# A change to a kernel

A Trainium2 kernel in raw Bass. Each change is traced through the code before it is run; then its result is given, and at the end why.

## The inputs

From the reference program:

~~~python
D_MODEL = 1024
BATCH = 1
SEQ = 1024
DEPTH = 2
N_A = DEPTH // 2
N_B = DEPTH - N_A
N_HEADS = 16
HEAD_DIM = D_MODEL // N_HEADS
CONV_WIDTH = 3
D_FF = ((8 * D_MODEL // 3 + 255) // 256) * 256
DILATED_GROUPS = ((128, 1), (512, 4), (2048, 16))
BLOCK = 128
EPS = 1e-6
kernel_name = "yoco_shortconv_dilated_alibi_trunk"
_drawn_inputs = setup_inputs
def setup_inputs(seed: int = 0) -> dict:
    key = jax.random.key(seed)
    ks = jax.random.split(key, 12)
    f32 = jnp.float32
    nrm = lambda k, shape, fan_in: jax.random.normal(k, shape, f32) * (fan_in ** -0.5)
    return {
        "x": jax.random.normal(ks[0], (BATCH, SEQ, D_MODEL), f32),
        "norm_g": 1.0 + 0.05 * jax.random.normal(ks[1], (DEPTH, 4, D_MODEL), f32),
        "conv_in_w": nrm(ks[2], (N_A, D_MODEL, 3 * D_MODEL), D_MODEL),
        "conv_w": nrm(ks[3], (N_A, CONV_WIDTH, D_MODEL), CONV_WIDTH),
        "conv_out_w": nrm(ks[4], (N_A, D_MODEL, D_MODEL), D_MODEL),
        "kv_norm_g": 1.0 + 0.05 * jax.random.normal(ks[5], (D_MODEL,), f32),
        "kv_w": nrm(ks[6], (D_MODEL, 2 * D_MODEL), D_MODEL),
        "q_w": nrm(ks[7], (N_B, D_MODEL, D_MODEL), D_MODEL),
        "o_w": nrm(ks[8], (N_B, D_MODEL, D_MODEL), D_MODEL),
        "ffn_in_w": nrm(ks[9], (DEPTH, D_MODEL, 2 * D_FF), D_MODEL),
        "ffn_out_w": nrm(ks[10], (DEPTH, D_FF, D_MODEL), D_FF),
    }
def setup_inputs(seed=0):
    import zlib
    import numpy as np
    out = dict(_drawn_inputs(seed))
    spreads = {}
    factors = {}
    for name, (base, spread) in spreads.items():
        noise = np.random.default_rng([zlib.crc32(name.encode()), seed]).standard_normal(out[name].shape)
        drawn = base * np.exp(spread * noise) if base else spread * noise
        out[name] = __import__('jax').numpy.asarray(drawn.astype(out[name].dtype))
    for name, factor in factors.items():
        out[name] = (out[name] * factor).astype(out[name].dtype)
    return out
~~~

## The kernel

This version passes the check below. Parts that the changes do not touch are left out, as marked.

~~~python
from contextlib import ExitStack
import numpy as np
import concourse.bass as bass
from concourse import mybir
F32 = mybir.dt.float32
F32R = mybir.dt.float32r
BF16 = mybir.dt.bfloat16
F16 = mybir.dt.float16
I32 = mybir.dt.int32
ALU = mybir.AluOpType
ACT = mybir.ActivationFunctionType
P = 128
HALF = 512
EPS = 1e-6
MASKED = 1e30
DILATED_GROUPS = ((128, 1), (512, 4), (2048, 16))
RAW_RING = 2
SPLIT_RING = 3
CREDIT = 16
PHASES = ("norm0", "conv_in", "conv_out", "norm1", "ffn0", "norm2",
          "attn", "oturn", "oproj", "norm3", "ffn1", "norm4")
class Signal:
    def __init__(self, sem, per_phase):
        self.sem = sem
        self.start = {}
        total = CREDIT
        for ph in PHASES:
            self.start[ph] = total
            total += per_phase.get(ph, 0)
    def at(self, phase, count):
        return self.sem, count + self.start[phase]
def trunk(nc, x, norm_g, conv_in_w, conv_w, conv_out_w, kv_norm_g, kv_w, q_w, o_w,
          ffn_in_w, ffn_out_w, out):
    _, SEQ, D = x.shape
    TT = SEQ // P
    KT = D // P
    DFF = ffn_out_w.shape[1]
    FT = DFF // P
    GROUPS = FT // 2
    HD = 64
    PAIRS = D // P
    STEPS = 2 * TT
    CHUNK = KT * P
# ... lines 44 to 52 left out
    CHUNKS = total
    with ExitStack() as ctx:
        sem = lambda name: ctx.enter_context(nc.semaphore(name))
        def place(names):
            made = {}
            with ExitStack() as scope:
                for name, shape, dt in names:
                    made[name] = scope.enter_context(nc.sbuf_tensor(name, [P, *shape], dt))
            return made
        keep = lambda name, shape, dt=F32: ctx.enter_context(nc.sbuf_tensor(name, [P, *shape], dt))
# ... lines 63 to 65 left out
        resid = keep("resid", [TT, D])
        raw = keep("raw", [RAW_RING, CHUNK])
        w_hi = keep("w_hi", [SPLIT_RING, CHUNK], F32R)
        w_lo = keep("w_lo", [SPLIT_RING, CHUNK], F32R)
        ident = keep("ident", [P])
        neg_half = keep("neg_half", [1])
        taps = keep("taps", [3, KT])
        gains = keep("gains", [3 * PAIRS + 2, KT])
        square0 = keep("square0", [TT])
# ... lines 75 to 84 left out
        rden = keep("rden", [2])
# ... lines 86 to 90 left out
                     ("acc", [TT, D], F32), ("hid_hi", [2, SEQ], F32R), ("hid_lo", [2, SEQ], F32R),
                     ("hid", [2, HALF], F32), ("silu_gate", [2, HALF], F32)])
        dist_i = place([("dist_i", [SEQ], I32)])["dist_i"]
        att = place([("pt_hi", [2, SEQ], F32R), ("pt_lo", [2, SEQ], F32R),
                     ("q_hi", [SEQ], F32R), ("q_lo", [SEQ], F32R),
                     ("k_hi", [2, SEQ], F32R), ("k_lo", [2, SEQ], F32R),
                     ("v_split", [2, TT, 2, P], F32R),
                     ("dist", [SEQ], F16), ("neg_log", [SEQ], F32), ("bias", [SEQ], F32),
                     ("scores", [2, SEQ], F32), ("v_t", [HALF], F32), ("o_parts", [2, P], F32)])
        c_gate, u, y, y_hi, y_lo = (conv[n] for n in ("c_gate", "u", "y", "y_hi", "y_lo"))
        junk, xn, g_post, g_pre, acc = (ffn[n] for n in ("junk", "xn", "g_post", "g_pre", "acc"))
        hid_hi, hid_lo, hid, silu_gate = (ffn[n] for n in ("hid_hi", "hid_lo", "hid", "silu_gate"))
        psum = ctx.enter_context(nc.psum_tensor("banks", [P, 8, HALF], F32))
        bank = lambda b: psum[:, b, :]
        two_banks = lambda b: psum[:, b:b + 2, :].rearrange("p a c -> p (a c)")
        x_spill = nc.dram_tensor("x_spill", (TT, P, D), F32, kind="Internal").ap()
# ... lines 107 to 111 left out
        spilled, x_back, stored = sem("spilled"), sem("x_back"), sem("stored")
        def signal(name, **per_phase):
            return Signal(sem(name), per_phase)
# ... lines 115 to 124 left out
        s_done = signal("s_done", attn=STEPS * PAIRS)
        p_turned = signal("p_turned", attn=STEPS * PAIRS)
        pv_done = signal("pv_done", attn=STEPS * PAIRS)
        hi_ready = signal("hi_ready", **chunks)
        c_done = signal("c_done", conv_in=2 * KT)
        yh_done = signal("yh_done", conv_in=2 * KT)
        mix_scaled = signal("mix_scaled", norm1=TT, norm3=TT)
# ... lines 132 to 135 left out
        silu_done = signal("silu_done", ffn0=2 * FT, ffn1=2 * FT)
        hh_done = signal("hh_done", ffn0=2 * FT, ffn1=2 * FT)
        k_hi_done = signal("k_hi_done", attn=2 * PAIRS)
        q_hi_done = signal("q_hi_done", attn=2 * PAIRS)
        v_done = signal("v_done", attn=2 * PAIRS)
        vv_hi = signal("vv_hi", attn=2 * PAIRS)
        exp_done = signal("exp_done", attn=STEPS * PAIRS)
        ph_done = signal("ph_done", attn=STEPS * PAIRS)
        o_done = signal("o_done", attn=STEPS * PAIRS)
        lo_ready = signal("lo_ready", **chunks)
        u_done = signal("u_done", conv_in=2 * KT)
        mix_done = signal("mix_done", conv_out=2 * TT, oproj=2 * TT)
# ... lines 148 to 163 left out
        max_done = signal("max_done", attn=STEPS * PAIRS)
        pl_done = signal("pl_done", attn=STEPS * PAIRS)
        rden_done = signal("rden_done", attn=STEPS * PAIRS)
        setup_step = signal("setup_step", norm0=3)
        gain_step = signal("gain_step", norm2=4)
        dist_ready = signal("dist_ready", attn=1)
        mean0_done = signal("mean0_done", conv_out=TT, oproj=TT)
# ... lines 171 to 173 left out
        mean2_done = signal("mean2_done", **with_pre)
        rstd2_done = signal("rstd2_done", **with_pre)
        acc_zero = signal("acc_zero", ffn0=1, ffn1=1)
        w_scaled = signal("w_scaled", attn=chunks["attn"] + 2)
        o_ready = signal("o_ready", attn=STEPS * PAIRS)
        def grant(eng, *signals):
            for s in signals:
                eng.sem_inc(s.sem, CREDIT)
        tile_of = lambda a, t: a[:, :, t * P:(t + 1) * P]
        by_tile = lambda a: a.rearrange("p (k c) -> p k c", c=P)
        def mixed(ph, t):
            return tile_of(mix_conv, t) if ph == "norm1" else by_tile(acc[:, t, :])
        LEFT = 3
        left = lambda a: a[:, 0:LEFT, :]
        right = lambda a: a[:, LEFT:, :]
        def row(g):
            return g.partition_broadcast(P)
        def turn_bank(ph, t):
            if ph == "oturn":
                return 4 if t == TT - 2 else 6
            if ph == "norm2":
                return 2 * (t % 2)
            return 2 * (t % 2) + 4 * (t // (TT // 2))
        LAG = {"norm0": (0, 0, 0, 2), "norm1": (1, 2, 3, 5), "norm2": (1, 2, 3, 5),
               "norm3": (1, 2, 3, 5), "norm4": (1, 0, 0, 0)}
        AFTER = {"norm1": "conv_out", "norm2": "ffn0", "norm3": "oproj", "norm4": "ffn1"}
        OF_MIXER = ("norm1", "norm3")
        def a_slot(n):
            return n % SPLIT_RING
        block = ctx.enter_context(nc.Block())
        RUN = 3
        PER_HALF = 3 * KT
        RUNS = 6 * PER_HALF // RUN
# ... lines 207 to 210 left out
        SCORE, PROB, OUT, VTURN, PROJ = 0, 2, 4, 5, 6
        @block.sync
        def _(sp):
            def column_chunk(w, col):
                return w.rearrange("(k p) n -> p k n", p=P)[:, :, bass.ds(col, P)]
            def load(n, src):
                fixed, moving = n
                s = fixed % RAW_RING
                sp.wait_ge(lo_ready.sem, moving + (fixed - RAW_RING + 1 + CREDIT))
                if not isinstance(moving, int):
                    sp.sem_inc(held_sp, 1)
                sp.dma_start(raw[:, s, :].rearrange("p (k c) -> p k c", c=src.shape[-1])
                             if len(src.shape) == 3 else raw[:, s, :], src).then_inc(raw_in[s], 16)
            def load_two_row_blocks(ph, w):
                for c in range(KT):
                    half, q = c // (KT // 2), c % (KT // 2)
                    load((chunk0[ph] + c, 0),
                         w.rearrange("(k p) n -> p k n", p=P)[:, 2 * q:2 * q + 2,
                                                             half * HALF:(half + 1) * HALF])
# ... lines 230 to 248 left out
                def load_x(t):
                    sp.dma_start(resid[:, t, :], x[0, t * P:(t + 1) * P, :]).then_inc(x_in[t], 16)
                def load_conv_in(pos, g):
                    f, part = pos // 3, (1, 2, 0)[pos % 3]
                    load((pos, g * 6), column_chunk(conv_in_w[0], g * (2 * P) + (part * D + f * P)))
# ... lines 254 to 283 left out
            for t in range(TT):
                sp.wait_ge(*x_new.at("norm4", t + 1))
                sp.dma_start(out[0, t * P:(t + 1) * P, :], resid[:, t, :]).then_inc(stored, 16)
            sp.wait_ge(stored, 16 * TT)
        @block.tensor
        def _(pe):
            grant(pe, half_done, chunk_done, tok_done, xt_turned, v_turned, s_done, p_turned,
                  pv_done)
            def weights(n, ph, moving=0):
                pe.wait_ge(*lo_ready.at(ph, moving + n))
            def half_product(slot, out_bank, h, hook=None):
                passes = [(w, a, k) for w, a in ((w_hi, x_hi), (w_hi, x_lo), (w_lo, x_hi))
                          for k in range(KT)]
                for i, (w, a, k) in enumerate(passes):
                    mm = pe.matmul(bank(out_bank), w[:, slot, k * P:(k + 1) * P],
                                   a[:, k, h * HALF:(h + 1) * HALF],
                                   start=(i == 0), stop=(i == len(passes) - 1))
                    if i == len(passes) - 1:
                        mm.then_inc((chunk_done if h else half_done).sem, 1)
                    if hook:
                        hook()
            def feature_product(slot, banks, free):
                for h in range(2):
                    free(h)
                    half_product(slot, banks + h, h)
# ... lines 309 to 312 left out
                def turn_between():
                    count[0] += 1
                    if count[0] % (3 * KT * 2 // (TT // 2)) == 0:
                        turn(norm_ph, TT // 2 - 1 + count[0] // (3 * KT * 2 // (TT // 2)))
# ... lines 317 to 321 left out
            def turn_tile(ph, t, src):
                pe.wait_ge(*xl_ready.at(ph, t if ph == "oturn" and t < TT - 2 else t - 1))
                b = turn_bank(ph, t)
                for k in range(KT):
                    mm = pe.transpose(psum[:, b + k // 4, (k % 4) * P:(k % 4 + 1) * P],
                                      src[:, k * P:(k + 1) * P], ident[:])
                mm.then_inc(xt_turned.sem, 1)
            def turn(ph, t):
                pe.wait_ge(*xn_ready.at(ph, t + 1))
                if ph in OF_MIXER:
                    pe.wait_ge(*mix_done.at(AFTER[ph], TT + turn_bank(ph, t) + 2))
                turn_tile(ph, t, xn[:, t % 2, :])
            def turn_output(t):
                done = TT if t >= TT - 2 else t + 1
                pe.wait_ge(*o_ready.at("attn", STEPS * PAIRS - TT + done))
                turn_tile("oturn", t, resid[:, t, :])
            def token_product(ph, a_hi, a_lo):
                for c in range(KT):
                    half, q = c // (KT // 2), c % (KT // 2)
                    last = q == KT // 2 - 1
                    weights(c + 1, ph)
                    slot = a_slot(chunk0[ph] + c)
                    for t in range(TT):
                        if ph == "oproj" and c == 0:
                            if t in (1, 2):
                                turn_output(TT - 3 + t)
                            pe.wait_ge(*xl_ready.at("oturn", t + 1 if t < TT // 2 else TT))
                        if half and q == 0:
                            pe.wait_ge(*mix_done.at(ph, t + 1))
                        passes = [(a, w, k) for a, w in ((a_hi, w_hi), (a_hi, w_lo), (a_lo, w_hi))
                                  for k in range(2)]
                        for i, (a, w, k) in enumerate(passes):
                            mm = pe.matmul(bank(t), a[:, 2 * q + k, t * P:(t + 1) * P],
                                           w[:, slot, k * HALF:(k + 1) * HALF],
                                           start=(q == 0 and i == 0),
                                           stop=(last and i == len(passes) - 1))
                        if t == TT - 1:
                            mm.then_inc(chunk_done.sem, 1)
                        elif last:
                            mm.then_inc(tok_done.sem, 1)
            pe.wait_ge(*setup_step.at("norm0", 3))
            for t in range(TT // 2):
                turn("norm0", t)
            def conv_in_product(g, pos):
                f = pos // 3
                weights(pos + 1, "conv_in", g * 6)
                def free(h):
                    if pos % 3 == 0:
                        pe.wait_ge(*u_done.at("conv_in", g * 4 + (2 * f - 1 + h)))
                    elif pos % 3 == 1:
                        pe.wait_ge(*ymul_done.at("conv_in", g * 4 + (2 * f - 1 + h)))
                    else:
                        pe.wait_ge(*c_done.at("conv_in", g * 4 + (2 * f + 1 + h)))
                feature_product(a_slot(pos), 2 * (pos % 2), free)
# ... lines 376 to 385 left out
            def ffn_layer(ph, norm_ph):
                base = chunk0[ph]
                def in_product(n, moving, j, part, tiles):
                    weights(n - base + 1, ph, moving)
                    def free(h):
                        pe.wait_ge(*(hid_done if part else silu_done).at(ph, tiles + (2 * j - 1 + h)))
                    feature_product(a_slot(n), 2 * part, free)
                def out_product(n, moving, g, turning=False):
# ... lines 394 to 444 left out
            def turn_values(r, h):
                moving, fixed = r
                before = moving * 2 + (2 * fixed + h)
                pe.wait_ge(*v_done.at("attn", before + 1))
                pe.wait_ge(*vv_lo.at("attn", before))
                for j in range(4):
                    mm = pe.transpose(psum[:, VTURN, j * P:(j + 1) * P],
                                      att["v_t"][:, j * P:(j + 1) * P], ident[:])
                mm.then_inc(v_turned.sem, 1)
            def attend(a, after):
                moving, fixed = a
                parity = fixed % 2
                steps = moving * STEPS + fixed * STEPS
                nxt = (moving, fixed + 1)
                def scores(s):
                    pair, s_in = fixed + s // STEPS, s % STEPS
                    e, i = s_in // TT, s_in % TT
                    rows = slice(HD * e, HD * e + HD)
                    n_keys = (i + 1) * P
                    pe.wait_ge(*max_done.at("attn", steps + s))
                    halves = moving * 2 + (2 * pair + 1 + i // 4)
                    pe.wait_ge(*q_lo_done.at("attn", halves))
                    for lo in range(0, n_keys, HALF):
                        hi = min(lo + HALF, n_keys)
                        passes = (("q_hi", "k_hi"), ("q_hi", "k_lo"), ("q_lo", "k_hi"))
                        for n, (q, k) in enumerate(passes):
                            mm = pe.matmul(psum[:, SCORE + lo // HALF, 0:hi - lo],
                                           att[q][rows, i * P:(i + 1) * P],
                                           att[k][rows, pair % 2, lo:hi],
                                           start=(n == 0), stop=(n == 2))
                    mm.then_inc(s_done.sem, 1)
                def turn_probs(s):
                    i = s % TT
                    pe.wait_ge(*exp_done.at("attn", steps + (s + 1)))
                    pe.wait_ge(*pl_done.at("attn", steps + s))
                    for j in range(i + 1):
                        mm = pe.transpose(psum[:, PROB + j // 4, (j % 4) * P:(j % 4 + 1) * P],
                                          att["scores"][:, s % 2, j * P:(j + 1) * P], ident[:])
                    mm.then_inc(p_turned.sem, 1)
                def outputs(s):
                    e, i = s // TT, s % TT
                    pe.wait_ge(*pl_done.at("attn", steps + (s + 1)))
                    pe.wait_ge(*vv_lo.at("attn", moving * 2 + (2 * fixed + 1 + i // 4)))
                    pe.wait_ge(*o_done.at("attn", steps + s))
                    for n in range(2 * (i + 1)):
                        j = n % (i + 1)
                        p = att["pt_hi" if n <= i else "pt_lo"]
                        mm = pe.matmul(psum[:, OUT, 0:P], p[:, s % 2, j * P:(j + 1) * P],
                                       att["v_split"][:, parity, j, e, :],
                                       start=(n == 0), stop=(n == 2 * i + 1))
                    mm.then_inc(pv_done.sem, 1)
                for s in range(STEPS):
                    runs = slots[s] if after else 0
                    first = ends[s] - slots[s] * RUN
                    def fill(r0, r1):
                        for i in range(first + r0 * RUN, first + r1 * RUN):
                            project(nxt, i)
                    third = (runs + 2) // 3
                    if s + 1 < STEPS or after:
                        scores(s + 1)
                    fill(0, min(third, runs))
                    turn_probs(s)
                    fill(min(third, runs), min(2 * third, runs))
                    if s >= 1:
                        outputs(s - 1)
                    if after and s in (ends_in[2] + 2, ends_in[3] + 2):
                        turn_values(nxt, 0 if s == ends_in[2] + 2 else 1)
                    fill(min(2 * third, runs), runs)
                    if not after and s >= TT + 3:
                        turn_output(s - TT - 3)
                outputs(STEPS - 1)
                if not after:
                    turn_output(TT - 3)
            pe.wait_ge(*xl_ready.at("norm2", TT // 2))
            for i in range(RUNS * RUN):
                if i and i % (PER_HALF // 4) == 0 and i <= PER_HALF:
                    turn("norm2", TT // 2 - 1 + i // (PER_HALF // 4))
# ... lines 522 to 527 left out
            for n, (q, k) in enumerate((("q_hi", "k_hi"), ("q_hi", "k_lo"), ("q_lo", "k_hi"))):
                mm = pe.matmul(psum[:, SCORE, 0:P], att[q][0:HD, 0:P], att[k][0:HD, 0, 0:P],
                               start=(n == 0), stop=(n == 2))
            mm.then_inc(s_done.sem, 1)
            with pe.Fori(0, PAIRS // 2 - 1) as g:
                for pp in range(2):
# ... lines 534 to 540 left out
        @block.scalar
        def _(act):
            grant(act, hi_ready, c_done, yh_done, sq0_done, mix_scaled, sq1_done, sq2_done, xh_ready,
                  silu_done, hh_done, k_hi_done, q_hi_done, v_done, vv_hi, exp_done, ph_done, o_done)
            def prepare(n, moving=0):
                if n >= CHUNKS:
                    return
                s = n % RAW_RING
                if chunk0["attn"] <= n < chunk0["oproj"] + 2:
                    act.wait_ge(w_scaled.sem, moving + (n - chunk0["attn"] + 1
                                                        + w_scaled.start["attn"]))
                elif isinstance(moving, int):
                    act.wait_ge(raw_in[s], 16 * (n // RAW_RING + 1))
                else:
                    act.wait_ge(raw_in[s], moving * (16 // RAW_RING) + 16 * (n // RAW_RING + 1))
                act.wait_ge(chunk_done.sem, moving + (n - SPLIT_RING + 1 + CREDIT))
                act.copy(w_hi[:, n % SPLIT_RING, :], raw[:, s, :]).then_inc(hi_ready.sem, 1)
            def product(ph, h, a_count, n_count):
                if h == 0:
                    act.wait_ge(*half_done.at(ph, a_count))
                else:
                    act.wait_ge(*chunk_done.at(ph, n_count))
            def high_part(ph, t):
                act.wait_ge(*xt_turned.at(ph, t + 1))
                act.copy(tile_of(x_hi, t), by_tile(two_banks(turn_bank(ph, t)))) \
                    .then_inc(xh_ready.sem, 1)
            last_square = []
            def square(src, sums, done, ph):
                if last_square:
                    act.wait_ge(*last_square[-1])
                junk_out = junk[:, 0:src.shape[-1]] if len(src.shape) == 2 else by_tile(junk[:])
                act.activation(junk_out, src, ACT.Square, accum_out=sums).then_inc(done.sem, 1)
            def norm(ph, late=CHUNKS):
                post, pre = ph != "norm0", ph != "norm4"
# ... lines 575 to 612 left out
            def token_product(ph):
                for c in range(KT):
                    prepare(chunk0[ph] + c + 2)
                    if c == KT // 2:
                        act.wait_ge(*chunk_done.at(ph, c + 1))
                        layer = 0 if ph == "conv_out" else 1
                        act.dma_start(g_pre[:], row(norm_g[layer, 2])).then_inc(pre_in, 16)
                    if c != KT // 2 - 1:
                        continue
                    for t in range(TT):
                        if t < TT - 1:
                            act.wait_ge(*tok_done.at(ph, t + 1))
                        else:
                            act.wait_ge(*chunk_done.at(ph, c + 1))
                        square(bank(t), square0[:, t:t + 1], sq0_done, ph)
                        last_square.append(sq0_done.at(ph, t + 1))
# ... lines 629 to 649 left out
                def silu(n, moving, j, tiles):
                    for h in range(2):
                        product(ph, h, tiles + (2 * j + 1), moving + (n + 1))
                        act.wait_ge(*hid_done.at(ph, tiles + (2 * j - 1 + h)))
                        act.activation(silu_gate[:, h, :], bank(h), ACT.Silu) \
                            .then_inc(silu_done.sem, 1)
                def hidden_high(j, tiles):
                    for h in range(2):
                        act.wait_ge(*hid_done.at(ph, tiles + (2 * j + 1 + h)))
                        act.copy(hid_hi[:, j, h * HALF:(h + 1) * HALF], hid[:, h, :]) \
                            .then_inc(hh_done.sem, 1)
# ... lines 661 to 683 left out
            norm("norm2", chunk0["attn"] + 1)
            act.dma_start(x_spill.rearrange("t p d -> p t d"), resid[:]).then_inc(spilled, 16)
            def project(r, j):
                moving, fixed = r
# ... lines 688 to 691 left out
                if part == 0:
                    act.copy(att["k_hi"][:, fixed % 2, cols], bank(PROJ + h)) \
                        .then_inc(k_hi_done.sem, 1)
                elif part == 1:
                    act.wait_ge(*v_turned.at("attn", moving * 2 + (2 * fixed + h)))
                    act.copy(att["v_t"][:], bank(PROJ + h)).then_inc(v_done.sem, 1)
                else:
                    act.wait_ge(*s_done.at("attn", moving * STEPS
                                           + (fixed * STEPS - (1 - h) * TT // 2)))
                    act.activation(att["q_hi"][:, cols], bank(PROJ + h), ACT.Copy,
                                   scale=-float(HD) ** -0.5).then_inc(q_hi_done.sem, 1)
            def values_high(r, h):
                moving, fixed = r
                act.wait_ge(*v_turned.at("attn", moving * 2 + (2 * fixed + h + 1)))
                act.copy(att["v_split"][:, fixed % 2, 4 * h:4 * h + 4, :, 0:HD],
                         bank(VTURN).rearrange("p (j e d) -> p j e d", e=2, d=HD)) \
                    .then_inc(vv_hi.sem, 1)
            def attend(a, after):
                moving, fixed = a
# ... lines 711 to 714 left out
                def probs_high(s):
                    n = (s % TT + 1) * P
                    act.wait_ge(*p_turned.at("attn", steps + (s + 1)))
                    act.wait_ge(*pv_done.at("attn", steps + (s - 1)))
                    act.copy(att["pt_hi"][:, s % 2, 0:n], two_banks(PROB)[:, 0:n]) \
                        .then_inc(ph_done.sem, 1)
                def outputs(s):
                    act.wait_ge(*pv_done.at("attn", steps + (s + 1)))
                    act.wait_ge(*rden_done.at("attn", steps + (s + 1)))
                    act.wait_ge(*o_ready.at("attn", steps + (s - 1)))
                    act.activation(att["o_parts"][:, s % 2, :], psum[:, OUT, 0:P],
                                   ACT.Copy, scale=rden[:, s % 2:s % 2 + 1]) \
                        .then_inc(o_done.sem, 1)
                for s in range(STEPS):
                    if not after and s >= TT + 4:
                        high_part("oturn", s - TT - 4)
                    probs_high(s)
                    if s + 1 < STEPS or after:
                        exponentials(steps, s + 1)
                    if s >= 1:
                        outputs(s - 1)
                    if not after:
                        continue
                    for c, step in enumerate((1, ends_in[1] + 1, ends_in[3] + 1)):
# ... lines 739 to 743 left out
                    for h in range(2):
                        if s == ends_in[2 + h] + 3:
                            values_high(nxt, h)
                outputs(STEPS - 1)
                if not after:
                    for t in range(TT - 4, TT):
                        high_part("oturn", t)
            def exponentials(steps, s):
                n = (s % TT + 1) * P
                act.wait_ge(*max_done.at("attn", steps + (s + 1)))
                act.wait_ge(*rden_done.at("attn", steps + (s - 1)))
                act.activation(att["scores"][:, s % 2, 0:n], att["scores"][:, s % 2, 0:n],
                               ACT.Exp, bias=neg_max[:, s % 2:s % 2 + 1], scale=-1.0,
                               accum_out=den[:, s % 2:s % 2 + 1]).then_inc(exp_done.sem, 1)
            prepare(chunk0["attn"] + 2)
            for j in range(6):
# ... lines 760 to 770 left out
            act.wait_ge(*xl_ready.at("oturn", TT))
            act.wait_ge(spilled, 16)
            act.dma_start(resid[:], x_spill.rearrange("t p d -> p t d")).then_inc(x_back, 16)
            act.dma_start(g_post[:], row(norm_g[1, 1])).then_inc(post_in, 16)
            token_product("oproj")
# ... lines 776 to 779 left out
        def _(dve):
# ... lines 781 to 785 left out
            def prepare(n, moving=0):
                if n >= CHUNKS:
                    return
                dve.wait_ge(hi_ready.sem, moving + (n + 1 + CREDIT))
                dve.tensor_tensor(w_lo[:, n % SPLIT_RING, :], raw[:, n % RAW_RING, :],
                                  f32(w_hi[:, n % SPLIT_RING, :]), ALU.subtract) \
                   .then_inc(lo_ready.sem, 1)
            def product(ph, h, a_count, n_count):
                if h == 0:
                    dve.wait_ge(*half_done.at(ph, a_count))
                else:
                    dve.wait_ge(*chunk_done.at(ph, n_count))
            def low_part(ph, t):
                dve.wait_ge(*xh_ready.at(ph, t + 1))
                dve.tensor_tensor(tile_of(x_lo, t), by_tile(two_banks(turn_bank(ph, t))),
                                  f32(tile_of(x_hi, t)), ALU.subtract).then_inc(xl_ready.sem, 1)
            posts = {"norm1": 1, "norm2": 2, "norm3": 3, "norm4": 4}
            pres = {"norm0": 1, "norm1": 2, "norm3": 3}
            def take_output(ph, half, t):
                if half:
                    dve.wait_ge(*sq1_done.at({"conv_out": "norm1", "oproj": "norm3"}[ph], t + 1))
                else:
                    dve.wait_ge(*sq0_done.at(ph, t + 1))
                if ph == "conv_out":
                    dst = mix_conv[:, 4 * half:4 * half + 4, t * P:(t + 1) * P]
                else:
                    dst = by_tile(acc[:, t, half * HALF:(half + 1) * HALF])
                dve.tensor_tensor(dst, by_tile(bank(t)),
                                  by_tile(g_post[:, half * HALF:(half + 1) * HALF]),
                                  ALU.mult).then_inc(mix_done.sem, 1)
            def add_output(ph, o, chunks_done, g):
                t, h = o // 2, o % 2
                if o < 2 * TT - 1:
                    dve.wait_ge(*tok_done.at(ph, g * (2 * TT - 1) + (o + 1)))
                else:
                    dve.wait_ge(*chunk_done.at(ph, chunks_done))
                dve.wait_ge(*add_done.at(ph, g * (2 * TT) + (o - 2 * TT + 1)))
                a = acc[:, t, h * HALF:(h + 1) * HALF]
                dve.tensor_tensor(a, a, bank(4 + o % 4), ALU.add).then_inc(add_done.sem, 1)
# ... lines 825 to 873 left out
            def token_product(ph):
                for c in range(KT):
                    prepare(chunk0[ph] + c + 2)
                    if c == KT // 2 - 1:
                        dve.wait_ge(post_in, 16 * (1 if ph == "conv_out" else 3))
                        for t in range(TT):
                            take_output(ph, 0, t)
# ... lines 881 to 927 left out
                def hidden(n, moving, j, tiles):
                    for h in range(2):
                        product(ph, h, tiles + (2 * j + 2), moving + (n + 1))
                        dve.wait_ge(*silu_done.at(ph, tiles + (2 * j + 1 + h)))
                        dve.wait_ge(*hl_done.at(ph, tiles + (2 * j - 1 + h)))
                        dve.tensor_tensor(hid[:, h, :], silu_gate[:, h, :], bank(2 + h),
                                          ALU.mult).then_inc(hid_done.sem, 1)
                def hidden_low(j, tiles):
                    for h in range(2):
                        cols = slice(h * HALF, (h + 1) * HALF)
                        dve.wait_ge(*hh_done.at(ph, tiles + (2 * j + 1 + h)))
                        dve.tensor_tensor(hid_lo[:, j, cols], hid[:, h, :],
                                          f32(hid_hi[:, j, cols]), ALU.subtract) \
                           .then_inc(hl_done.sem, 1)
# ... lines 942 to 968 left out
                def table(ins):
                    ins.then_inc(table_step.sem, 1)
                    done[0] += 1
                    dve.wait_ge(*table_step.at("attn", done[0] - 1))
# ... lines 973 to 1014 left out
            def values_low(r, h):
                moving, fixed = r
                dve.wait_ge(*vv_hi.at("attn", moving * 2 + (2 * fixed + h + 1)))
                v = att["v_split"][:, fixed % 2, 4 * h:4 * h + 4]
                dve.tensor_tensor(v[:, :, :, HD:P],
                                  bank(VTURN).rearrange("p (j e d) -> p j e d", e=2, d=HD),
                                  f32(v[:, :, :, 0:HD]), ALU.subtract).then_inc(vv_lo.sem, 1)
            def head_bias(moving, fixed, e):
                dve.wait_ge(*slope_ready.at("attn", moving + (fixed + 1)))
                dve.scalar_tensor_tensor(out=bias, in0=dist, scalar=slope[:, e:e + 1],
                                         in1=neg_log, op0=ALU.mult, op1=ALU.add) \
                   .then_inc(bias_ready.sem, 1)
                dve.wait_ge(*bias_ready.at("attn", moving * 2 + (2 * fixed + e + 1)))
                if e:
                    dve.tensor_scalar(slope[:], slope[:], 0.5, None, ALU.mult) \
                       .then_inc(slope_ready.sem, 1)
            def negated_scores(steps, s):
                n = (s % TT + 1) * P
                dve.wait_ge(*s_done.at("attn", steps + (s + 1)))
                dve.wait_ge(*p_turned.at("attn", steps + (s - 1)))
                dve.sem_inc(held, 1)
                dve.tensor_tensor_reduce(
                    out=att["scores"][:, s % 2, 0:n], in0=two_banks(SCORE)[:, 0:n],
                    in1=att["bias"][:, SEQ - n:SEQ], scale=1.0, scalar=3e38,
                    op0=ALU.add, op1=ALU.min,
                    accum_out=neg_max[:, s % 2:s % 2 + 1]).then_inc(max_done.sem, 1)
            def attend(a, after):
# ... lines 1042 to 1046 left out
                def probs_low(s):
                    n = (s % TT + 1) * P
                    dve.wait_ge(*ph_done.at("attn", steps + (s + 1)))
                    dve.tensor_tensor(att["pt_lo"][:, s % 2, 0:n], two_banks(PROB)[:, 0:n],
                                      f32(att["pt_hi"][:, s % 2, 0:n]), ALU.subtract) \
                       .then_inc(pl_done.sem, 1)
                def invert(s):
                    dve.wait_ge(*exp_done.at("attn", steps + (s + 1)))
                    dve.wait_ge(*o_done.at("attn", steps + (s - 1)))
                    dve.reciprocal(rden[:, s % 2:s % 2 + 1], den[:, s % 2:s % 2 + 1]) \
                       .then_inc(rden_done.sem, 1)
                for s in range(STEPS):
                    if s + 1 == TT or s + 1 == STEPS and after:
                        dve.wait_ge(*max_done.at("attn", steps + (s + 1)))
                        head_bias(moving, fixed + (s + 1) // STEPS, (s + 1) // TT % 2)
                    if s + 1 < STEPS or after:
# ... lines 1063 to 1100 left out
        @block.gpsimd
        def _(pool):
            grant(pool, setup_step, gain_step, dist_ready, mean0_done, mean1_done, rstd1_done, x_new,
                  mean2_done, rstd2_done, acc_zero, w_scaled, o_ready)
            step = [0]
            def setup(ins):
                ins.then_inc(setup_step.sem, 1)
                step[0] += 1
                pool.wait_ge(*setup_step.at("norm0", step[0]))
            setup(pool.memset(neg_half[:], -0.5))
            setup(pool.memset(ident[:], 0.0))
            setup(pool.affine_select(out=ident[:], in_=ident[:], compare_op=ALU.not_equal, fill=1.0,
                                     base=0, pattern=[[-1, P]], channel_multiplier=1))
            def inverse_root(sums, means, out_, t, before, mean_sig, rstd_sig, ph):
                pool.wait_ge(*before.at(ph, t + 1))
                pool.tensor_scalar(means[:, t:t + 1], sums[:, t:t + 1], 1.0 / D, EPS,
                                   ALU.mult, ALU.add).then_inc(mean_sig.sem, 1)
                root(means, out_, t, mean_sig, rstd_sig, ph)
            def root(means, out_, t, mean_sig, rstd_sig, ph):
                pool.wait_ge(*mean_sig.at(ph, t + 1))
                pool.tensor_tensor(out_[:, t:t + 1], means[:, t:t + 1], neg_half[:], ALU.pow) \
                    .then_inc(rstd_sig.sem, 1)
            def first_means(ph):
                for t in range(TT):
                    pool.wait_ge(*sq0_done.at(ph, t + 1))
                    pool.tensor_scalar(mean0[:, t:t + 1], square0[:, t:t + 1], 1.0 / D, EPS,
                                       ALU.mult, ALU.add).then_inc(mean0_done.sem, 1)
            def norm(ph):
                post, pre = ph != "norm0", ph != "norm4"
# ... lines 1130 to 1132 left out
                for i in range(TT + max(lag1, lag2)):
# ... lines 1134 to 1145 left out
                    if post and 0 <= t < TT:
# ... lines 1147 to 1149 left out
                        x_tile = part(by_tile(resid[:, t, :]))
                        pool.tensor_tensor(x_tile, x_tile, m, ALU.add).then_inc(x_new.sem, 1)
                    t = i - lag2
                    if pre and 0 <= t < TT:
                        inverse_root(square2, mean2, rstd2, t, sq2_done, mean2_done, rstd2_done, ph)
            def zero_acc(ph, before, before_ph):
                pool.wait_ge(*before.at(before_ph, TT))
                pool.memset(acc[:], 0.0).then_inc(acc_zero.sem, 1)
# ... lines 1158 to 1162 left out
            def scale_chunk(c, moving=0):
                n = chunk0["attn"] + c
                s = n % RAW_RING
                if isinstance(moving, int):
                    pool.wait_ge(raw_in[s], 16 * (n // RAW_RING + 1))
                    gain = gains[:, c, :]
                else:
                    pool.wait_ge(raw_in[s], moving * (16 // RAW_RING) + 16 * (n // RAW_RING + 1))
                    gain = gains[:, bass.ds(moving + c, 1), :].rearrange("p a k -> p (a k)")
                w = by_tile(raw[:, s, :])
                pool.tensor_tensor(w, w, gain.unsqueeze(2).broadcast_to([P, KT, P]), ALU.mult) \
                    .then_inc(w_scaled.sem, 1)
            pool.wait_ge(consts_in, 16 * 5)
            pool.memset(gains[:, 3 * PAIRS:, :], 1.0).then_inc(gain_step.sem, 1)
# ... lines 1177 to 1189 left out
            def attend(a, after):
                moving, fixed = a
                for s in range(STEPS):
                    if after:
                        for c, step in enumerate((0, ends_in[1], ends_in[3])):
                            if s == step:
                                scale_chunk(3 * (fixed + 1) + 2 + c,
                                            moving if isinstance(moving, int) else moving * 3)
                    e, i = s // TT, s % TT
                    pool.wait_ge(*o_done.at("attn", moving * STEPS + (fixed * STEPS + s + 1)))
                    if s == 0:
                        pool.wait_ge(spilled, 16)
                    o = att["o_parts"][:, s % 2, :]
                    pool.tensor_tensor(resid[:, i, bass.ds(moving * P + (fixed * P + e * HD), HD)],
                                       o[:, 0:HD], o[:, HD:P], ALU.add).then_inc(o_ready.sem, 1)
            for c in (2, 3, 4):
                scale_chunk(c)
            with pool.Fori(0, PAIRS // 2 - 1) as g:
# ... lines 1208 to 1215 left out
_INS = ("x", "norm_g", "conv_in_w", "conv_w", "conv_out_w", "kv_norm_g", "kv_w", "q_w", "o_w",
        "ffn_in_w", "ffn_out_w")
def kernel(**inputs):
# ... lines 1219 to 1222 left out
    for name in _INS:
        a = np.ascontiguousarray(inputs[name])
        arrays[f"in_{name}"] = a
        args.append(nc.dram_tensor(f"in_{name}", a.shape, mybir.dt.from_np(a.dtype),
                                   kind="ExternalInput").ap())
    shape = tuple(inputs["x"].shape)
    result = nc.dram_tensor("result", shape, F32, kind="ExternalOutput").ap()
# ... lines 1230 to 1233 left out
~~~

## The check

Each version is built for the chip and then run in the instruction-level simulator with its race detector on. The run must end, and the outputs must be finite and agree with the reference within bounds. A version can fail by a data race, a semaphore race, a deadlock, NaN or inf, wrong values, a read of memory that it has not written, or a refusal by the build. The simulator fills memory that was never written with NaN and refuses most reads of bytes that still belong to an earlier tile.

## Change 1, to the kernel above

~~~diff
--- before.py
+++ after.py
@@ -68,6 +68,7 @@
         w_hi = keep("w_hi", [SPLIT_RING, CHUNK], F32R)
         w_lo = keep("w_lo", [SPLIT_RING, CHUNK], F32R)
         ident = keep("ident", [P])
+        fold = keep("fold", [HD])
         neg_half = keep("neg_half", [1])
         taps = keep("taps", [3, KT])
         gains = keep("gains", [3 * PAIRS + 2, KT])
@@ -91,12 +92,12 @@
                      ("acc", [TT, D], F32), ("hid_hi", [2, SEQ], F32R), ("hid_lo", [2, SEQ], F32R),
                      ("hid", [2, HALF], F32), ("silu_gate", [2, HALF], F32)])
         dist_i = place([("dist_i", [SEQ], I32)])["dist_i"]
-        att = place([("pt_hi", [2, SEQ], F32R), ("pt_lo", [2, SEQ], F32R),
+        att = place([("pt", [2, 2, SEQ], F32R),
                      ("q_hi", [SEQ], F32R), ("q_lo", [SEQ], F32R),
                      ("k_hi", [2, SEQ], F32R), ("k_lo", [2, SEQ], F32R),
                      ("v_split", [2, TT, 2, P], F32R),
                      ("dist", [SEQ], F16), ("neg_log", [SEQ], F32), ("bias", [SEQ], F32),
-                     ("scores", [2, SEQ], F32), ("v_t", [HALF], F32), ("o_parts", [2, P], F32)])
+                     ("scores", [2, SEQ], F32), ("v_t", [HALF], F32), ("o_parts", [2 * P], F32)])
         c_gate, u, y, y_hi, y_lo = (conv[n] for n in ("c_gate", "u", "y", "y_hi", "y_lo"))
         junk, xn, g_post, g_pre, acc = (ffn[n] for n in ("junk", "xn", "g_post", "g_pre", "acc"))
         hid_hi, hid_lo, hid, silu_gate = (ffn[n] for n in ("hid_hi", "hid_lo", "hid", "silu_gate"))
@@ -125,6 +126,7 @@
         s_done = signal("s_done", attn=STEPS * PAIRS)
         p_turned = signal("p_turned", attn=STEPS * PAIRS)
         pv_done = signal("pv_done", attn=STEPS * PAIRS)
+        o_folded = signal("o_folded", attn=STEPS * PAIRS)
         hi_ready = signal("hi_ready", **chunks)
         c_done = signal("c_done", conv_in=2 * KT)
         yh_done = signal("yh_done", conv_in=2 * KT)
@@ -141,6 +143,7 @@
         vv_hi = signal("vv_hi", attn=2 * PAIRS)
         exp_done = signal("exp_done", attn=STEPS * PAIRS)
         ph_done = signal("ph_done", attn=STEPS * PAIRS)
+        parts_done = signal("parts_done", attn=STEPS * PAIRS)
         o_done = signal("o_done", attn=STEPS * PAIRS)
         lo_ready = signal("lo_ready", **chunks)
         u_done = signal("u_done", conv_in=2 * KT)
@@ -164,7 +167,7 @@
         max_done = signal("max_done", attn=STEPS * PAIRS)
         pl_done = signal("pl_done", attn=STEPS * PAIRS)
         rden_done = signal("rden_done", attn=STEPS * PAIRS)
-        setup_step = signal("setup_step", norm0=3)
+        setup_step = signal("setup_step", norm0=4)
         gain_step = signal("gain_step", norm2=4)
         dist_ready = signal("dist_ready", attn=1)
         mean0_done = signal("mean0_done", conv_out=TT, oproj=TT)
@@ -175,7 +178,6 @@
         rstd2_done = signal("rstd2_done", **with_pre)
         acc_zero = signal("acc_zero", ffn0=1, ffn1=1)
         w_scaled = signal("w_scaled", attn=chunks["attn"] + 2)
-        o_ready = signal("o_ready", attn=STEPS * PAIRS)
         def grant(eng, *signals):
             for s in signals:
                 eng.sem_inc(s.sem, CREDIT)
@@ -288,7 +290,7 @@
         @block.tensor
         def _(pe):
             grant(pe, half_done, chunk_done, tok_done, xt_turned, v_turned, s_done, p_turned,
-                  pv_done)
+                  pv_done, o_folded)
             def weights(n, ph, moving=0):
                 pe.wait_ge(*lo_ready.at(ph, moving + n))
             def half_product(slot, out_bank, h, hook=None):
@@ -333,7 +335,7 @@
                 turn_tile(ph, t, xn[:, t % 2, :])
             def turn_output(t):
                 done = TT if t >= TT - 2 else t + 1
-                pe.wait_ge(*o_ready.at("attn", STEPS * PAIRS - TT + done))
+                pe.wait_ge(*o_done.at("attn", STEPS * PAIRS - TT + done))
                 turn_tile("oturn", t, resid[:, t, :])
             def token_product(ph, a_hi, a_lo):
                 for c in range(KT):
@@ -359,7 +361,7 @@
                             mm.then_inc(chunk_done.sem, 1)
                         elif last:
                             mm.then_inc(tok_done.sem, 1)
-            pe.wait_ge(*setup_step.at("norm0", 3))
+            pe.wait_ge(*setup_step.at("norm0", 4))
             for t in range(TT // 2):
                 turn("norm0", t)
             def conv_in_product(g, pos):
@@ -486,13 +488,18 @@
                     pe.wait_ge(*pl_done.at("attn", steps + (s + 1)))
                     pe.wait_ge(*vv_lo.at("attn", moving * 2 + (2 * fixed + 1 + i // 4)))
                     pe.wait_ge(*o_done.at("attn", steps + s))
-                    for n in range(2 * (i + 1)):
-                        j = n % (i + 1)
-                        p = att["pt_hi" if n <= i else "pt_lo"]
-                        mm = pe.matmul(psum[:, OUT, 0:P], p[:, s % 2, j * P:(j + 1) * P],
+                    for j in range(i + 1):
+                        mm = pe.matmul(psum[:, OUT, 0:2 * P].rearrange("p (n q) -> p n q", n=2),
                                        att["v_split"][:, parity, j, e, :],
-                                       start=(n == 0), stop=(n == 2 * i + 1))
+                                       att["pt"][:, s % 2, :, j * P:(j + 1) * P],
+                                       start=(j == 0), stop=(j == i))
                     mm.then_inc(pv_done.sem, 1)
+                def fold_output(s):
+                    pe.wait_ge(*parts_done.at("attn", steps + (s + 1)))
+                    for n in range(2):
+                        mm = pe.matmul(psum[:, OUT, 0:HD], att["o_parts"][:, n * P:(n + 1) * P],
+                                       fold[:], start=(n == 0), stop=(n == 1))
+                    mm.then_inc(o_folded.sem, 1)
                 for s in range(STEPS):
                     runs = slots[s] if after else 0
                     first = ends[s] - slots[s] * RUN
@@ -503,6 +510,8 @@
                     if s + 1 < STEPS or after:
                         scores(s + 1)
                     fill(0, min(third, runs))
+                    if s >= 2:
+                        fold_output(s - 2)
                     turn_probs(s)
                     fill(min(third, runs), min(2 * third, runs))
                     if s >= 1:
@@ -512,7 +521,9 @@
                     fill(min(2 * third, runs), runs)
                     if not after and s >= TT + 3:
                         turn_output(s - TT - 3)
+                fold_output(STEPS - 2)
                 outputs(STEPS - 1)
+                fold_output(STEPS - 1)
                 if not after:
                     turn_output(TT - 3)
             pe.wait_ge(*xl_ready.at("norm2", TT // 2))
@@ -541,7 +552,7 @@
         @block.scalar
         def _(act):
             grant(act, hi_ready, c_done, yh_done, sq0_done, mix_scaled, sq1_done, sq2_done, xh_ready,
-                  silu_done, hh_done, k_hi_done, q_hi_done, v_done, vv_hi, exp_done, ph_done, o_done)
+                  silu_done, hh_done, k_hi_done, q_hi_done, v_done, vv_hi, exp_done, ph_done, parts_done, o_done)
             def prepare(n, moving=0):
                 if n >= CHUNKS:
                     return
@@ -716,14 +727,20 @@
                     n = (s % TT + 1) * P
                     act.wait_ge(*p_turned.at("attn", steps + (s + 1)))
                     act.wait_ge(*pv_done.at("attn", steps + (s - 1)))
-                    act.copy(att["pt_hi"][:, s % 2, 0:n], two_banks(PROB)[:, 0:n]) \
+                    act.copy(att["pt"][:, s % 2, 0, 0:n], two_banks(PROB)[:, 0:n]) \
                         .then_inc(ph_done.sem, 1)
-                def outputs(s):
+                def parts(s):
                     act.wait_ge(*pv_done.at("attn", steps + (s + 1)))
+                    act.wait_ge(*o_folded.at("attn", steps + s))
+                    act.copy(att["o_parts"][:], psum[:, OUT, 0:2 * P]).then_inc(parts_done.sem, 1)
+                def store(s):
+                    e, i = s // TT, s % TT
+                    act.wait_ge(*o_folded.at("attn", steps + (s + 1)))
                     act.wait_ge(*rden_done.at("attn", steps + (s + 1)))
-                    act.wait_ge(*o_ready.at("attn", steps + (s - 1)))
-                    act.activation(att["o_parts"][:, s % 2, :], psum[:, OUT, 0:P],
-                                   ACT.Copy, scale=rden[:, s % 2:s % 2 + 1]) \
+                    if s == 0:
+                        act.wait_ge(spilled, 16)
+                    act.activation(resid[:, i, bass.ds(moving * P + (fixed * P + e * HD), HD)],
+                                   psum[:, OUT, 0:HD], ACT.Copy, scale=rden[:, s % 2:s % 2 + 1]) \
                         .then_inc(o_done.sem, 1)
                 for s in range(STEPS):
                     if not after and s >= TT + 4:
@@ -731,8 +748,10 @@
                     probs_high(s)
                     if s + 1 < STEPS or after:
                         exponentials(steps, s + 1)
+                    if s >= 2:
+                        store(s - 2)
                     if s >= 1:
-                        outputs(s - 1)
+                        parts(s - 1)
                     if not after:
                         continue
                     for c, step in enumerate((1, ends_in[1] + 1, ends_in[3] + 1)):
@@ -744,7 +763,9 @@
                     for h in range(2):
                         if s == ends_in[2 + h] + 3:
                             values_high(nxt, h)
-                outputs(STEPS - 1)
+                store(STEPS - 2)
+                parts(STEPS - 1)
+                store(STEPS - 1)
                 if not after:
                     for t in range(TT - 4, TT):
                         high_part("oturn", t)
@@ -1047,8 +1068,8 @@
                 def probs_low(s):
                     n = (s % TT + 1) * P
                     dve.wait_ge(*ph_done.at("attn", steps + (s + 1)))
-                    dve.tensor_tensor(att["pt_lo"][:, s % 2, 0:n], two_banks(PROB)[:, 0:n],
-                                      f32(att["pt_hi"][:, s % 2, 0:n]), ALU.subtract) \
+                    dve.tensor_tensor(att["pt"][:, s % 2, 1, 0:n], two_banks(PROB)[:, 0:n],
+                                      f32(att["pt"][:, s % 2, 0, 0:n]), ALU.subtract) \
                        .then_inc(pl_done.sem, 1)
                 def invert(s):
                     dve.wait_ge(*exp_done.at("attn", steps + (s + 1)))
@@ -1101,7 +1122,7 @@
         @block.gpsimd
         def _(pool):
             grant(pool, setup_step, gain_step, dist_ready, mean0_done, mean1_done, rstd1_done, x_new,
-                  mean2_done, rstd2_done, acc_zero, w_scaled, o_ready)
+                  mean2_done, rstd2_done, acc_zero, w_scaled)
             step = [0]
             def setup(ins):
                 ins.then_inc(setup_step.sem, 1)
@@ -1111,6 +1132,7 @@
             setup(pool.memset(ident[:], 0.0))
             setup(pool.affine_select(out=ident[:], in_=ident[:], compare_op=ALU.not_equal, fill=1.0,
                                      base=0, pattern=[[-1, P]], channel_multiplier=1))
+            setup(pool.tensor_tensor(fold[:], ident[:, 0:HD], ident[:, HD:P], ALU.add))
             def inverse_root(sums, means, out_, t, before, mean_sig, rstd_sig, ph):
                 pool.wait_ge(*before.at(ph, t + 1))
                 pool.tensor_scalar(means[:, t:t + 1], sums[:, t:t + 1], 1.0 / D, EPS,
@@ -1195,13 +1217,6 @@
                             if s == step:
                                 scale_chunk(3 * (fixed + 1) + 2 + c,
                                             moving if isinstance(moving, int) else moving * 3)
-                    e, i = s // TT, s % TT
-                    pool.wait_ge(*o_done.at("attn", moving * STEPS + (fixed * STEPS + s + 1)))
-                    if s == 0:
-                        pool.wait_ge(spilled, 16)
-                    o = att["o_parts"][:, s % 2, :]
-                    pool.tensor_tensor(resid[:, i, bass.ds(moving * P + (fixed * P + e * HD), HD)],
-                                       o[:, 0:HD], o[:, HD:P], ALU.add).then_inc(o_ready.sem, 1)
             for c in (2, 3, 4):
                 scale_chunk(c)
             with pool.Fori(0, PAIRS // 2 - 1) as g:
~~~

### Trace

**Step 1. Hunks in order.**
- `fold` [128, 64] F32, 256 B per partition.
- `pt` [2, 2, SEQ] F32R replaces `pt_hi`/`pt_lo`; `o_parts` becomes one [2*P] buffer.
- Signals: `o_folded` (PE) and `parts_done` (ACT) added, `o_ready` removed, `setup_step` counts 4. Both grants are added and the pool grant loses `o_ready`.
- `turn_output` waits on `o_done`.
- PE `outputs`: operands swapped, writes bank 4 columns 0:256. `fold_output` writes bank 4 columns 0:64.
- PE loop: `fold_output(s - 2)` before `turn_probs(s)`, plus a tail.
- ACT: `probs_high` writes `pt[.., 0, ..]`; `outputs` splits into `parts` (PSUM to `o_parts`) and `store` (PSUM to `resid`).
- DVE `probs_low` writes `pt[.., 1, ..]`.
- Pool: a fourth setup instruction; the `o_done` wait, `spilled` wait and add are removed.

**Step 2. Arithmetic of the new product.** The skill's matmul is `lhsT.T @ rhs`. The stationary operand is `v_split[:, parity, j, e, :]` (128 keys × 128, hi then lo features) and the moving one is `pt[:, s%2, :, jP:(j+1)P]` (128 keys × 2 × 128 queries). The output is [128 features, 2, 128] = 256 fp32 columns, 1 KiB, inside one bank. `fold[d', d]` is `ident[d', d] + ident[d', 64+d]`, so it is one at d'=d and at d'=64+d. `fold_output` uses `o_parts[:, nP:(n+1)P]` as stationary, giving [128 queries, 64], and sums n=0,1. That is (p_hi+p_lo)(v_hi+v_lo), the four terms the old code added. Queries are again on partitions, so `scale=rden[:, s%2:s%2+1]` is per query as needed. Both fold operands are plain F32; both product operands are F32R written by engines under that dtype.

**Step 3. Is `fold` written before PE reads it?** Pool's `setup` waits after each instruction, so the add sees the finished `ident`. PE begins with `pe.wait_ge(*setup_step.at("norm0", 4))`, value 20, reached only after the fourth increment. Closed.

**Step 4. Bank 4 accumulation and reuse.** Step s=0: PE `outputs(0)` waits `o_done` at steps+0. ACT `parts(0)` waits `pv_done` steps+1. `fold_output(0)` waits `parts_done` steps+1, so it overwrites columns 0:64 only after the copy has read them. `store(0)` waits `o_folded` steps+1. `outputs(1)` waits `o_done` steps+1, hence after `store(0)` read the bank. Middle s=7: `outputs(7)` waits `o_done` steps+7, that is `store(6)`. Last: `outputs(15)` waits `store(14)`; the next pair's `outputs(0)` waits all 16. Each group's first matmul has `start`, and groups never interleave in this bank. No two engines can meet there.

**Step 5. Single-buffered `o_parts`.** `parts(s)` waits `o_folded` steps+s, meaning folds 0..s-1 have finished reading. `fold_output(s)` waits the copy's own increment. One buffer is enough.

**Step 6. Other rings.** `probs_high(s)` waits `pv_done` steps+(s-1), so `outputs(s-2)` has released `pt[s%2]`; `probs_low(s)` follows it by `ph_done`. `invert(s)` waits `o_done` steps+(s-1), so `store(s-2)` has read `rden[s%2]` before it is rewritten. `exponentials(s)` waits `invert(s-2)` for `den`. These remain right with `o_done` moved to `store`.

**Step 7. Does the later `o_done` close a cycle?** In iteration s=5 PE runs `scores(6)`, `fold_output(3)`, `turn_probs(5)`, `outputs(4)`. `outputs(4)` needs `store(3)`. ACT's iteration 5 reaches `store(3)` after `probs_high(5)`, which needs `turn_probs(5)` (earlier on PE) and `outputs(3)` (previous iteration), and after `exponentials(6)`. That needs `negated_scores(6)`, fed by `scores(6)` and `turn_probs(4)`, and `invert(4)`, which needs `store(2)` from ACT iteration 4. `store(3)` also needs `fold_output(3)`, earlier on PE, whose `parts(3)` is in ACT iteration 4. `parts(4)` then needs `outputs(4)`. No edge goes back.

`invert(5)` now needs `store(3)`, which needs `negated_scores(6)`. The DVE loop's remaining order is left out; its printed part opens the `if s + 1 < STEPS or after` branch straight after the bias, before any `invert`. The fills also depend on left-out DVE lines, and no printed line shows a cycle.

**Step 8. Pair ends.** PE: `fold_output(14)`, `outputs(15)`, `fold_output(15)`. ACT: `store(14)`, `parts(15)`, `store(15)`. `outputs(15)` needs `store(14)`, which needs fold 14; `parts(15)` needs `outputs(15)` and fold 14; fold 15 needs `parts(15)`. The ladder alternates cleanly. Each signal gains 16 per pair, matching `STEPS * PAIRS`.

**Step 9. The output turns in the last pair.** At s=11 PE calls `turn_output(0)`, needing `o_done` for step 8, i.e. `store(8)` in ACT iteration 10, whose fold 8 is in PE iteration 10. At s=15 `turn_output(4)` needs `store(12)`, ACT iteration 14, and the low part of tile 3, whose `high_part` opens ACT iteration 15. That needs ACT iteration 14 to end, with `outputs(13)` and `turn_output(3)` from PE iteration 14. `turn_output(5)` needs tile 4's `high_part`, after `store(15)`; PE has issued fold 15 by then. Tile 6 turns into banks 4 and 5, but waits `o_done` for all TT steps, so the final `store` has left bank 4.

**Step 10. `resid` moved from pool to ACT.** The write overwrites what the spill DMA reads; `store` keeps `if s == 0: act.wait_ge(spilled, 16)` before every pair's first write. PE's transposes wait on `o_done`, attached to the storing activation. The return DMA waits `xl_ready` of all `oturn` tiles, hence after those transposes. ScalarE may read PSUM and write SBUF; the dynamic slice is 64 columns along the free dimension, ending at 7*128+64+64 = 1024 on the last pair.

**Step 11. Pool without its pacing.** Could it scale too early? `scale_chunk` still waits `raw_in[s]`; the load behind it waits `lo_ready` of the chunk two earlier, and that split waits `w_scaled`. Thus neither the data nor the `raw_in` count can run ahead. Pool's lines after the loop are left out; the printed norm adds and `zero_acc` wait on signals rather than on the removed block.

**Step 12. Space and aliases.** `pt` is 16384 B, the same as the old pair; `o_parts` stays 1024 B, so `att` keeps its 78848 B and later offsets. Only the 256 B of `fold` are added; the full total depends on left-out declarations. Semaphores grow by one net. At its base `pt` overlays earlier buffers, with the DVE now writing the second 4 KiB first. That write follows the score, exponential and transpose chain that comes after the tables and norm2 tiles.

**Step 13. Weighing.** No printed line gives a fault. The riskiest access is the fold's overwrite of bank 4 while ACT uses it, closed by `parts_done` before the fold and by `o_done` before the next product. Remaining doubt lies in the left-out DVE order, the unformed space total and ACT's register-addressed write. The forecast is a pass.

Verdict before the run: it passes the check (chance of passing: 83 in 100).

### Result

The version passed the check.

## Why change 1 passed

A near version deadlocked:

~~~text
DeadlockException: Deadlock detected!
simulate(): machine quiescent with 45 timeline(s) still parked — deadlock:
  core 0 I-10308: parked on SemWait { wait: SyncWait { sync_type: semaphore, id: 131, ant_name: Some("sq0_done"), wait_mode: sem_ge_imm, wait_value: Some(25), wait_reg: None }, receive_overhead_ns: 35 }
  core 0 I-300: parked on SemWait { wait: SyncWait { sync_type: semaphore, id: 145, ant_name: Some("lo_ready"), wait_mode: sem_ge_imm, wait_value: Some(141), wait_reg: None }, receive_overhead_ns: 0 }
[cut]
~~~

From that version to this one:

~~~diff
--- before.py
+++ after.py
@@ -524,7 +524,7 @@
                 fold_output(STEPS - 2)
                 outputs(STEPS - 1)
+                fold_output(STEPS - 1)
                 if not after:
                     turn_output(TT - 3)
-                fold_output(STEPS - 1)
             pe.wait_ge(*xl_ready.at("norm2", TT // 2))
             for i in range(RUNS * RUN):
~~~

The tail of the last pair could most easily have broken. `turn_output(TT - 3)` turns tile 5. Its `turn_tile` waits `xl_ready` at `("oturn", 5)`, so tile 4's low part must be done, and that needs `high_part("oturn", 4)`. The Scalar loop covers tiles 0 to 3; tile 4 comes after `store(STEPS - 1)`. That store waits `o_folded` at `steps + 16`, the increment of `fold_output(15)`. Here the fold precedes the turn on the Tensor queue, so every wait points to earlier work.

The near version put the fold after the turn. The cycle is then: tile 5's turn waits for tile 4's low part, that for its high part, that for `store(15)`, that for fold 15, which stands behind the turn on the in-order Tensor queue.

The message does not name this pair. Its `sq0_done` wait for 25 is likely the first `oproj` square, taking credit 16 plus 8 `conv_out` tiles, parked downstream because `oproj` never starts. The `lo_ready` wait for 141 is likely downstream too; what is printed does not show its engine. The deciding rule comes from the code: a wait must not depend on work queued behind it on the same engine. Its behaviour on a chip is not run.

The trace in hindsight. The forecast was right. Step 9 decided it: "`turn_output(5)` needs tile 4's `high_part`, after `store(15)`; PE has issued fold 15 by then" is the very order that the near version reverses. Step 8 supplies the ladder that leads to fold 15. 

Step 7 rested partly on the left-out order of the DVE loop and fills, step 11 on left-out pool lines, and step 12 on a space total that could not be formed. The pass settles for the build and simulator that space suffices, that the run ends, and that the register-addressed `resid` write is accepted; it settles nothing about a chip.

To carry over. When a change makes one engine's store wait on a new instruction of another engine, check at the loop's tail that the new instruction is queued before any wait that depends on work following that store.
